# A change to a kernel

A Trainium2 kernel in raw Bass. Each change is traced through the code before it is run; then its result is given, and at the end why.

## The inputs

From the reference program:

~~~python
D_MODEL = 1024
BATCH = 1
SEQ = 256
DEPTH = 2
DEC_BATCH = 8
DEC_SEQ = 1
PAST_LEN = 2048
PAGE_SIZE = 128
D_CONV = D_MODEL // 2
CONV_W = 3
RET_HEADS = 4
RET_DK = 128
RET_DV = 128
D_RET = RET_HEADS * RET_DK
RET_CHUNK = 128
ROPE_BASE = 10000.0
D_FF = 3584
N_EXPERTS = 8
TOP_K = 2
D_EXPERT = 3584
D_PLE = 256
EPS = 1e-6
N_IN = 3 * D_CONV + 4 * D_RET + 2 * D_MODEL
N_DENSE = (DEPTH + 1) // 2
N_MOE = DEPTH // 2
kernel_name = "hybrid_conv_retention_moe_decoder_step"
_drawn_inputs = setup_inputs
def setup_inputs(seed: int = 0) -> dict:
    key = jax.random.key(seed)
    ks = jax.random.split(key, 32)
    f32 = jnp.float32
    nrm = lambda k, shape, scale: jax.random.normal(k, shape, f32) * scale
    gain = lambda k, shape: 1.0 + 0.02 * jax.random.normal(k, shape, f32)
    return {
        "x_prompt": nrm(ks[0], (BATCH, SEQ, D_MODEL), 1.0),
        "x_sample": nrm(ks[1], (DEC_BATCH, DEC_SEQ, D_MODEL), 1.0),
        "state_conv": nrm(ks[2], (DEPTH, DEC_BATCH, CONV_W - 1, D_CONV), 1.0),
        "state_ret": nrm(ks[3], (DEPTH, DEC_BATCH, RET_HEADS, RET_DK, RET_DV), 0.1),
        "p_prompt": nrm(ks[4], (DEPTH, BATCH, SEQ, D_PLE), 1.0),
        "p_sample": nrm(ks[5], (DEPTH, DEC_BATCH, DEC_SEQ, D_PLE), 1.0),
        "norm_mix_g": gain(ks[6], (DEPTH, D_MODEL)),
        "w_in": nrm(ks[7], (DEPTH, D_MODEL, N_IN), D_MODEL ** -0.5),
        "conv_w": nrm(ks[8], (DEPTH, CONV_W, D_CONV), CONV_W ** -0.5),
        "w_conv_out": nrm(ks[9], (DEPTH, D_CONV, D_MODEL), D_CONV ** -0.5),
        "w_ret_out": nrm(ks[10], (DEPTH, RET_HEADS * RET_DV, D_MODEL), (RET_HEADS * RET_DV) ** -0.5),
        "w_o": nrm(ks[11], (DEPTH, D_MODEL, D_MODEL), D_MODEL ** -0.5),
        "norm_ffn_g": gain(ks[12], (DEPTH, D_MODEL)),
        "w_dense_gu": nrm(ks[13], (N_DENSE, D_MODEL, 2 * D_FF), D_MODEL ** -0.5),
        "w_dense_down": nrm(ks[14], (N_DENSE, D_FF, D_MODEL), D_FF ** -0.5),
        "w_router": nrm(ks[15], (N_MOE, D_MODEL, N_EXPERTS), D_MODEL ** -0.5),
        "w_exp_gu": nrm(ks[16], (N_MOE, N_EXPERTS, D_MODEL, 2 * D_EXPERT), D_MODEL ** -0.5),
        "w_exp_down": nrm(ks[17], (N_MOE, N_EXPERTS, D_EXPERT, D_MODEL), D_EXPERT ** -0.5),
        "norm_ple_g": gain(ks[18], (DEPTH, D_MODEL)),
        "w_ple": nrm(ks[19], (DEPTH, D_PLE, D_MODEL), D_PLE ** -0.5),
        "w_ple_gate": nrm(ks[20], (DEPTH, D_MODEL, D_MODEL), D_MODEL ** -0.5),
        "norm_final_g": gain(ks[21], (D_MODEL,)),
    }
def setup_inputs(seed=0):
    import zlib
    import numpy as np
    out = dict(_drawn_inputs(seed))
    spreads = {}
    factors = {'norm_ple_g': 5.186, 'norm_final_g': 2.73}
    for name, (base, spread) in spreads.items():
        noise = np.random.default_rng([zlib.crc32(name.encode()), seed]).standard_normal(out[name].shape)
        drawn = base * np.exp(spread * noise) if base else spread * noise
        out[name] = __import__('jax').numpy.asarray(drawn.astype(out[name].dtype))
    for name, factor in factors.items():
        out[name] = (out[name] * factor).astype(out[name].dtype)
    return out
~~~

## The kernel

This version passes the check below. Parts that the changes do not touch are left out, as marked.

~~~python
import math
import numpy as np
import concourse.bass as bass
from concourse import mybir
from contextlib import ExitStack
D = 1024
SEQ = 256
NB = 8
T = SEQ + NB
KT = D // 128
DC = 512
NH = 4
# ... lines 13 to 15 left out
NE = 8
# ... lines 17 to 22 left out
TT = 88
CH = 2048
RAW, CAST = 6, 3
AHEAD = 2
RING = 3
C_ID, C_ONE, C_CENT = 0, 128, 256
# ... lines 29 to 34 left out
NCONST = C_TRI + TT
# ... lines 36 to 80 left out
ITEMS = 3 * NE
# ... lines 82 to 93 left out
TB = tile_bases()
NORM_OF = {("in", 0): 0, ("ffn", 0): 1, ("ple", 0): 2, ("in", 1): 3, ("ffn", 1): 4, ("ple", 1): 5}
GAIN = {0: 0, 3: 8, 1: 16, 4: 24, 2: 32, 5: 40, 6: 48}
CONVW = 56
def program(nc, A, O):
# ... lines 99 to 102 left out
    with es:
# ... lines 104 to 114 left out
        con = sb("con", [128, NCONST])
# ... lines 116 to 123 left out
        rstd = sb("rstd", [128, T])
# ... lines 125 to 131 left out
        PS = es.enter_context(nc.psum_tensor("PS", [128, 8, 512], F32))
# ... lines 133 to 143 left out
        zt = z[:, :].rearrange("p (t c) -> p t c", c=T)
# ... lines 145 to 172 left out
        yh, yl = xh[:, D:2 * D], xl[:, D:2 * D]
        sel = ph[0:TT, 0:2, :].rearrange("p a t -> p (a t)")[:, 0:384].rearrange("p (i s) -> p i s", i=3)
        selT = pl[:, 0, :]
# ... lines 176 to 191 left out
        tile_ready, tile_taken = sem("tile_ready"), sem("tile_taken")
# ... lines 193 to 195 left out
        pool_chain, dve_chain = sem("pool_chain"), sem("dve_chain")
# ... lines 197 to 217 left out
        psig = sem("psig")
        wr_hi, wr_lo = sem("wr_hi"), sem("wr_lo")
        tok_ready, tokh_done, tokl_done = sem("tok_ready"), sem("tokh_done"), sem("tokl_done")
        logit_ready, route_act, route_dve, rank_ready, routed = (
            sem("logit_ready"), sem("route_act"), sem("route_dve"), sem("rank_ready"), sem("routed"))
# ... lines 223 to 230 left out
        scat_ready, scat_taken, moe_done = sem("scat_ready"), sem("scat_taken"), sem("moe_done")
# ... lines 232 to 234 left out
        sq2_ready, lgT_ready, lgT_done, count_ready = (sem("sq2_ready"), sem("lgT_ready"),
                                                       sem("lgT_done"), sem("count_ready"))
# ... lines 237 to 283 left out
        def _(sp):
# ... lines 285 to 290 left out
            sp.dma_start(con[:, 0:256], A["constants"][:, 0:256]).then_inc(in_id, 16)
# ... lines 292 to 298 left out
            for l in range(DEPTH):
                b = CB[l]
                win = rows(A["w_in"][l], 8)
                if l == 0:
                    for i in range(14):
                        load(b["in"] + i, win[:, :, 256 * i:256 * i + 256])
                        if i == 1:
                            sp.dma_start(con[:, 256:], A["constants"][:, 256:]).then_inc(in_con, 16)
# ... lines 307 to 358 left out
        def _(pool):
            n_chain = [0]
            def link(ins):
                n_chain[0] += 1
                ins.then_inc(pool_chain, 1)
                pool.wait_ge(pool_chain, n_chain[0])
            def squares(norm):
                tiles = {0: 5, 5: 5, 6: 6}.get(norm, KT)
# ... lines 367 to 390 left out
            for l in range(DEPTH):
# ... lines 392 to 405 left out
                pool.wait_ge(tile_taken, t["in"] + 12)
# ... lines 407 to 440 left out
                for j in range(KT):
                    pool.wait_ge(tile_taken, t["ret"] + j + 1)
                    pool.tensor_tensor(zt[:, j, :], zt[:, j, :], zt[:, 16 + j, :], ALU.add).then_inc(m32, 1)
# ... lines 444 to 453 left out
        def dense_act(act, cast, root, split_x):
            b, t = CB[0], TB[0]
            def pair(q, c, tile, turns=0):
                gb = ffn_tiles(q)[0]
                cast(c + AHEAD, turns)
                act.wait_ge(tile_taken, tile + 2 + 12 * turns)
                nc.scalar.activation(gb, gb, ACT.Silu).then_inc(f_silu, 1)
                cast(c + 1 + AHEAD, turns)
# ... lines 462 to 465 left out
            for hf in range(2):
                c0 = b["ffn"] + 22 * hf
                t0 = t[f"gu{hf}"]
                if hf == 0:
                    cast(c0 + AHEAD)
                    root(1)
                    act.wait_ge(tile_taken, t0 + 2)
                    nc.scalar.activation(ffn_tiles(0)[0], ffn_tiles(0)[0], ACT.Silu).then_inc(f_silu, 1)
                    cast(c0 + 1 + AHEAD)
                else:
                    pair(7, c0, t0)
                with act.Fori(0, 2) as it:
                    for q in range(3):
                        pair(7 * hf + 1 + q, c0 + 2 + 2 * q, t0 + 4 + 4 * q, it)
                        hi(7 * hf + q, q, it)
# ... lines 481 to 492 stand in the diff
                if i == 0:
                    root(norm)
                if last and i == 1:
# ... lines 496 to 505 stand in the diff
        def after(eng, sem_, n):
            if not (isinstance(n, int) and n <= 0):
                eng.wait_ge(sem_, n)
        def moe_act(act, cast, root, split_x):
            b = CB[1]["ffn"]
# ... lines 511 to 536 left out
            def full(c, turns, m):
                for s in range(6):
                    cast(c + s + AHEAD, turns)
# ... lines 540 to 543 left out
            def item(it, before):
                t0 = it * MOE_TURNS
                if before is not None:
                    act.wait_ge(y_ready, before + 1)
                    for i in range(2):
                        nc.scalar.activation(yh[:, 512 * i:512 * i + 512], PS[:, i, :], ACT.Copy,
                                             scale=sgate[:, 0:1]).then_inc(yh_done, 1)
                for s in range(4):
                    cast(b + s + AHEAD, t0)
# ... lines 553 to 562 left out
                for s in range(2):
                    cast(b + 40 + s + AHEAD, t0)
            act.wait_ge(routed, 1)
            n = act.value_load(passes[0:1, 0:1], min_val=1, max_val=3)
            last = act.value_load(passes[0:1, 1:2], min_val=NE - 1, max_val=ITEMS - 1)
# ... lines 568 to 570 left out
            with act.Fori(0, last) as before:
                item(before + 1, before)
            act.wait_ge(y_ready, last + 1)
            for i in range(2):
                nc.scalar.activation(yh[:, 512 * i:512 * i + 512], PS[:, i, :], ACT.Copy,
                                     scale=sgate[:, 0:1]).then_inc(yh_done, 1)
            split_x(5)
            ple_act(act, cast, root, split_x, 1, n * (NE * MOE_TURNS))
        def slot_chunk(b, s):
            return (b["conv"] if s < 2 else b["gate"] - 2) + s
        def gate_tile(n):
            return zt[:, 8 + n % 4, :] if n < 8 else zt[:, 8 + n, :]
        @block.scalar
        def _(act):
            def cast(c, turns=0):
                act.wait_ge(raw_landed[c % RAW], 16 * (c // RAW + 1) + 16 * turns)
                if not (isinstance(turns, int) and c + RAW * turns < CAST):
                    act.wait_ge(chunk_begun, RAW * turns + c - CAST + 2)
                nc.scalar.activation(whi[:, c % CAST, :], raw[:, c % RAW, :], ACT.Copy).then_inc(hi_done, 1)
            def split_x(norm, tiles=range(KT)):
                for j in tiles:
                    act.wait_ge(*x_at(norm, j))
                    nc.scalar.activation(xht[:, j, :], x[:, j, :], ACT.Copy,
                                         scale=vec[:, GAIN[norm] + j:GAIN[norm] + j + 1]).then_inc(xh_ready, 1)
# ... lines 595 to 610 left out
            act.wait_ge(tile_taken, 1)
            split_x(0, range(0, 1))
            cast(0)
            split_x(0, range(1, 8))
            cast(1)
            for l in range(DEPTH):
                b, t = CB[l], TB[l]
                mixn = NORM_OF["in", l]
                cast(b["in"] + AHEAD)
                root(mixn)
                for i in range(1, 14):
                    cast(b["in"] + i + AHEAD)
# ... lines 623 to 632 left out
                def sigmoids(s):
                    for n in (2 * s - 4, 2 * s - 3):
                        act.wait_ge(tile_taken, t["gate"] + n + 1)
                        g = gate_tile(n)
                        nc.scalar.activation(g, g, ACT.Sigmoid).then_inc(gsig, 1)
                for s in range(SLOTS):
# ... lines 639 to 659 left out
                    cast(slot_chunk(b, s) + AHEAD)
                    if s > 2:
                        sigmoids(s - 1)
# ... lines 663 to 667 left out
                sigmoids(9)
# ... lines 669 to 672 left out
                def m_round(j):
                    act.wait_ge(m32, 8 * l + j + 1)
                    nc.scalar.activation(frt[:, 8 + j, :], zt[:, j, :], ACT.Copy).then_inc(m_hi, 1)
                def take_pw(j):
                    p = t["pw"] + j
                    act.wait_ge(tile_ready, p + 1)
                    nc.scalar.activation(zt[:, 20 + j, :], PS[:, p % RING, 0:T], ACT.Copy).then_inc(tile_taken, 1)
                for i in range(2):
                    cast(b["ret"] + i + AHEAD)
                    for j in range(4 * i, 4 * i + 4 - i):
                        m_round(j)
                act.wait_ge(tile_taken, t["pw"])
                take_pw(0)
                m_round(7)
                take_pw(1)
                take_pw(2)
                cast(b["pw"] + AHEAD)
                for j in range(3, KT):
# ... lines 691 to 697 stand in the diff
                else:
                    moe_act(act, cast, root, split_x)
            act.wait_ge(stat_ready, 6)
            nc.scalar.activation(frs[:, 0, :], PS[0:TT, 1, 0:3], ACT.Sqrt, bias=epsb[0:TT, :],
# ... lines 702 to 707 left out
        def dense_dve(dve, v, cast, recip, take, split_x):
            b, t = CB[0], TB[0]
            def pair(q, c, p, turns=0, first=False, pos=None):
                gb, ub_, ab = ffn_tiles(q)
                cast(c + AHEAD, turns)
                if first:
                    recip(1)
                for s in range(2):
                    take(p + s, gb[:, s, :], rstd[:, :], turns12=12 * turns)
                if pos is not None:
                    product(q - 1, p - 4, turns)
                cast(c + 1 + AHEAD, turns)
                if pos is not None:
                    rest(q - 1, pos, turns)
                for s in range(2):
                    take(p + 2 + s, ub_[:, s, :], rstd[:, :], turns12=12 * turns)
            def product(q, p, turns=0):
                gb, ub_, ab = ffn_tiles(q)
                dve.wait_ge(f_silu, q + 1 + 3 * turns)
                dve.wait_ge(tile_taken, p + 4 + 12 * turns)
# ... lines 728 to 734 left out
            for hf in range(2):
                c0, t0 = b["ffn"] + 22 * hf, t[f"gu{hf}"]
                pair(7 * hf, c0, t0, first=(hf == 0))
                with dve.Fori(0, 2) as it:
                    for q in range(3):
                        pair(7 * hf + 1 + q, c0 + 2 + 2 * q, t0 + 4 + 4 * q, it, pos=q)
                product(7 * hf + 6, t0 + 24)
# ... lines 742 to 772 stand in the diff
        def moe_dve(dve, v, cast, recip, take, split_x, link, n_chain, newton, more_squares):
            b = CB[1]["ffn"]
            recip_cols = rt[:, 0:3]
            dve.wait_ge(wr_hi, 1)
            v.tensor_tensor(wrl[:, :], wrr[:, :], wrh[:, :].bitcast(F32), ALU.subtract).then_inc(wr_lo, 1)
# ... lines 778 to 782 left out
            link(v.tensor_scalar(rt[:, 232:235], PS[0:TT, 7, 24:27], 1.0 / D, EPS, ALU.mult, ALU.add))
            link(v.reciprocal(rg[:, :, 0], recip_cols))
# ... lines 785 to 793 left out
            mask = rt[:, 150:174].rearrange("p (t e) -> p t e", t=3)
            gm = rt[:, 174:222].rearrange("p (i t e) -> p i t e", i=2, t=3)
            cnt = rt[0:1, 222:232]
            link(v.tensor_tensor(lg, PS[0:TT, 7, 0:24].rearrange("p (t e) -> p t e", t=3),
# ... lines 798 to 808 left out
            link(v.tensor_copy(idf[:, :, :], idx[:, :, :]))
# ... lines 810 to 821 left out
            v.tensor_tensor(mask, eq[:, 0], eq[:, 1], ALU.add).then_inc(route_dve, 1)
# ... lines 823 to 826 left out
            link(v.tensor_scalar(posm[:, :, 0:NE], PS[0:TT, 7, 32:56].rearrange("p (t e) -> p t e", t=3),
                                 10000.0, None, ALU.add))
            link(v.tensor_tensor(posm[:, :, 0:NE], posm[:, :, 0:NE], mask, ALU.mult))
            link(v.tensor_scalar(posm[:, :, 0:NE], posm[:, :, 0:NE], -10000.0, None, ALU.add))
# ... lines 831 to 836 left out
            link(v.tensor_tensor(den, ex[:, :, 0], ex[:, :, 1], ALU.add))
            link(v.reciprocal(rden, den))
            link(v.tensor_tensor(gt, ex, rden.unsqueeze(2).to_broadcast([TT, 3, 2]), ALU.mult))
            for i in range(2):
                link(v.tensor_tensor(gm[:, i], eq[:, i], gt[:, :, i:i + 1].to_broadcast([TT, 3, 8]), ALU.mult))
            for ps in range(3):
# ... lines 843 to 849 stand in the diff
            v.tensor_copy(passes[:, 0:1], cnt[:, 9:10]).then_inc(dve_chain, 1)
            for ps in range(1, 3):
                v.tensor_scalar(posm[:, :, NE * ps:NE * ps + NE], posm[:, :, 0:NE], -128.0 * ps, None,
                                ALU.add).then_inc(dve_chain, 1)
            v.tensor_scalar(posm[:, :, ITEMS:ITEMS + 1], posm[:, :, 0:1], -384.0, None, ALU.add).then_inc(dve_chain, 1)
# ... lines 855 to 863 left out
                    v.tensor_tensor(gl[:, 512 * i:512 * i + 512], PS[:, 5 + i, :],
                                    gh[:, 512 * i:512 * i + 512].bitcast(F32), ALU.subtract).then_inc(gl_done, 1)
            def outputs(it):
                for i in range(2):
                    dve.wait_ge(yh_done, it * 2 + i + 1)
# ... lines 869 to 878 stand in the diff
                v.scalar_tensor_tensor(aam, PS[:, 3, :], srs[:, 0:1], sgm, ALU.mult, ALU.mult).then_inc(aa_done, 1)
            def lo(m):
                dve.wait_ge(aTh_done, m + 1)
                v.tensor_tensor(actT_l, PS[:, 4, :], actT_h.bitcast(F32), ALU.subtract).then_inc(aTl_done, 1)
            def full(c, turns, m):
                for s in range(6):
                    if s == 2:
                        lo(m - 1)
                    cast(c + s + AHEAD, turns)
                    if s == 4:
                        product(m)
            def item(it, before):
                t0 = it * MOE_TURNS
                back = (lambda tiles: scattered(before, tiles)) if before is not None else (lambda tiles: None)
                if before is not None:
                    outputs(before)
                cast(b + AHEAD, t0)
                cast(b + 1 + AHEAD, t0)
# ... lines 897 to 900 left out
                cast(b + 2 + AHEAD, t0)
                back((2, 3))
                cast(b + 3 + AHEAD, t0)
# ... lines 904 to 906 left out
                cast(b + 4 + AHEAD, t0)
                back((6, 7))
                dve.wait_ge(selT_ready, it + 1)
                v.tensor_copy(selT, PS[:, 7, 128:128 + T]).then_inc(selT_done, 1)
                select(slice(1, 2) if before is None else it + 1)
                cast(b + 5 + AHEAD, t0)
                lo(it * 7)
                for s in range(2, 6):
                    cast(b + 4 + s + AHEAD, t0)
# ... lines 916 to 922 left out
                for s in range(2):
                    cast(b + 40 + s + AHEAD, t0)
            dve.wait_ge(routed, 1)
            n = dve.value_load(passes[0:1, 0:1], min_val=1, max_val=3)
            last = dve.value_load(passes[0:1, 1:2], min_val=NE - 1, max_val=ITEMS - 1)
            gathered(0)
            turned(0)
            item(0, None)
# ... lines 931 to 937 stand in the diff
                split_x(40, 5, j)
                if j == 4:
                    more_squares()
            ple_dve(dve, v, cast, recip, take, split_x, 1, n * (NE * MOE_TURNS))
        @block.vector
        def _(dve):
            v = nc.vector
            n_chain = [0]
            def link(ins):
                n_chain[0] += 1
                ins.then_inc(dve_chain, 1)
                dve.wait_ge(dve_chain, n_chain[0])
            def cast(c, turns=0):
                dve.wait_ge(hi_done, RAW * turns + c + 1)
                v.tensor_tensor(wlo[:, c % CAST, :], raw[:, c % RAW, :],
                                whi[:, c % CAST, :].bitcast(F32), ALU.subtract).then_inc(lo_done, 1)
            def split_x(n8, norm, j):
                dve.wait_ge(xh_ready, n8 + j + 1)
                v.scalar_tensor_tensor(xlt[:, j, :], x[:, j, :], vec[:, GAIN[norm] + j:GAIN[norm] + j + 1],
                                       xht[:, j, :].bitcast(F32), ALU.mult, ALU.subtract).then_inc(xl_ready, 1)
            def newton(y, ms, last=None):
                link(v.tensor_tensor(ms, ms, y, ALU.mult))
                link(v.scalar_tensor_tensor(ms, ms, -0.5, y, ALU.mult, ALU.mult))
                if last is None:
                    link(v.scalar_tensor_tensor(y, ms, 1.5, y, ALU.add, ALU.mult))
                else:
                    v.scalar_tensor_tensor(y, ms, 1.5, y, ALU.add, ALU.mult).then_inc(last, 1)
            def more_squares():
                v.tensor_tensor(nwt[:, :], x[:, 5, :], x[:, 5, :], ALU.mult).then_inc(dve_chain, 1)
                n_chain[0] += 1
                for j in (6, 7):
                    link(v.tensor_tensor(sq_root[:, :], x[:, j, :], x[:, j, :], ALU.mult))
                    ins = v.tensor_tensor(nwt[:, :], nwt[:, :], sq_root[:, :], ALU.add)
                    if j == 6:
                        link(ins)
                ins.then_inc(sq2_ready, 1)
            def recip(norm):
                k = turn_of(norm)
                dve.wait_ge(root_ready, k + 1)
                v.tensor_scalar(nwt[:, :], PS[:, 3, 0:T], 1.0 / D, EPS, ALU.mult, ALU.add).then_inc(ms_ready, 1)
                link(v.reciprocal(rstd[:, :], sq_root[:, :]))
                dve.wait_ge(ms_ready, k + 1)
                newton(rstd[:, :], nwt[:, :], rstd_ready)
                dve.wait_ge(rstd_ready, k + 1)
            def take(p, dst, in1, op=ALU.mult, turns12=0):
                dve.wait_ge(tile_ready, p + 1 + turns12)
                v.tensor_tensor(dst, PS[:, p % RING, 0:T], in1, op).then_inc(tile_taken, 1)
            v.memset(epsb[:, :], EPS).then_inc(eps_done, 1)
            dve.wait_ge(tile_ready, 1)
            v.tensor_copy(vec[:, 0:56], PS[:, 0, 0:56]).then_inc(tile_taken, 1)
            for j in range(KT):
                dve.wait_ge(tile_ready, 2 + j)
                v.tensor_copy(x[:, j, :], PS[:, (1 + j) % RING, 0:T]).then_inc(tile_taken, 1)
                dve.wait_ge(tile_taken, 2 + j)
            cast(0)
            for j in range(KT):
                split_x(0, 0, j)
# ... lines 995 to 998 left out
            v.tensor_copy(cst[:, :, :, :].rearrange("p l k c -> p (l k c)"), PS[:, 9 % RING, 0:128]).then_inc(tile_taken, 1)
            cast(1)
            dve.wait_ge(in_con, 16)
            for l in range(DEPTH):
                b, t = CB[l], TB[l]
                mixn = NORM_OF["in", l]
                def w_in(i):
                    cast(b["in"] + i + AHEAD)
                    if i == 0:
                        recip(mixn)
                    for s in range(2):
                        take(t["in"] + 2 * i + s, zt[:, 2 * i + s, :], rstd[:, :])
# ... lines 1011 to 1013 left out
                def rope(X, half, n):
                    def tab(a, lo):
                        return a[lo:lo + 64, :].unsqueeze(1).to_broadcast([64, 4, T])
                    if half == 0:
                        v.tensor_tensor(rtmp[0:64], X[64:128], tab(sin, 64), ALU.mult).then_inc(dve_chain, 1)
                        n_chain[0] += 1
                        link(v.tensor_tensor(rtmp[64:128], X[0:64], tab(sin, 0), ALU.mult))
                    else:
                        link(v.tensor_tensor(X, X, cos.unsqueeze(1).to_broadcast([128, 4, T]), ALU.mult))
                        v.tensor_tensor(X, X, rtmp, ALU.add).then_inc(rope_ready, 1)
                        dve.wait_ge(rope_ready, n)
                old = cst[:, l, :, :].rearrange("p k (b w) -> p k b w", w=2)
                def conv(tap):
                    for j in range(4):
# ... lines 1028 to 1032 left out
                        else:
                            v.scalar_tensor_tensor(yp, ub[:, j, tap:tap + SEQ], w, yp, ALU.mult, ALU.add).then_inc(dve_chain, 1)
# ... lines 1035 to 1053 left out
                def gated(s):
                    for n in (2 * s - 4, 2 * s - 3):
                        dve.wait_ge(gsig, 16 * l + n + 1)
                        v.tensor_tensor(zt[:, n, :], zt[:, n, :], gate_tile(n), ALU.mult).then_inc(a_gated, 1)
                for s in range(SLOTS):
                    if 1 <= s < NH + 1:
                        r = 4 * l + s - 1
                        def state(hf):
                            dve.wait_ge(kv_outer, 2 * r + hf + 1)
                            S = St[r % 2][:, 512 * hf:512 * hf + 512]
                            v.scalar_tensor_tensor(S, S, float(np.float32(GAMMA[s - 1])), PS[:, 7, :],
                                                   ALU.mult, ALU.add).then_inc(s_new, 1)
# ... lines 1066 to 1077 left out
                    if s == 7:
                        dve.wait_ge(groot_ready, l + 1)
                        link(v.reciprocal(gstat[:, 1, :], gstat[:, 0, :]))
                        link(v.tensor_scalar(gstat[:, 0, :], PS[0:TT, 3, 0:12], 1.0 / DK, EPS, ALU.mult, ALU.add))
# ... lines 1082 to 1088 left out
                    cast(slot_chunk(b, s) + AHEAD)
# ... lines 1090 to 1098 left out
                    if s < 2:
                        for j in range(4 * s, 4 * s + 4):
                            p = t["conv"] + j
                            dve.wait_ge(tile_ready, p + 1)
                            v.tensor_copy(zt[:, j, :], PS[:, p % RING, 0:T]).then_inc(tile_taken, 1)
                    else:
                        for n in (2 * s - 4, 2 * s - 3):
                            take(t["gate"] + n, gate_tile(n), rstd[:, :])
                def m_rest(j):
                    dve.wait_ge(m_hi, 8 * l + j + 1)
                    v.tensor_tensor(frt[:, 16 + j, :], zt[:, j, :], frt[:, 8 + j, :].bitcast(F32),
                                    ALU.subtract).then_inc(m_lo, 1)
                dve.wait_ge(a_gated, 8 * (l + 1))
                for i in range(2):
                    for j in range(4 * i, 4 * i + 4):
                        if j % 4 == 2:
                            cast(b["ret"] + i + AHEAD)
                        p = t["ret"] + j
                        rg_ = zt[:, 16 + j, :]
                        dve.wait_ge(gsig, 16 * l + 8 + j + 1)
                        dve.wait_ge(tile_ready, p + 1)
                        v.tensor_tensor(rg_, PS[:, p % RING, 0:T], rg_, ALU.mult).then_inc(tile_taken, 1)
                        if j >= 2:
                            m_rest(j - 2)
                m_rest(6)
                m_rest(7)
                cast(b["pw"] + AHEAD)
                dve.wait_ge(tile_taken, t["o"])
# ... lines 1127 to 1139 stand in the diff
                else:
                    moe_dve(dve, v, cast, recip, take, split_x, link, n_chain, newton, more_squares)
            v.tensor_tensor(nwt[:, :], x[:, 6, :], x[:, 6, :], ALU.mult).then_inc(sq2_ready, 1)
            v.tensor_tensor(sq_root[:, :], x[:, 7, :], x[:, 7, :], ALU.mult).then_inc(sq2_ready, 1)
            dve.wait_ge(root_ready, 6)
            link(v.tensor_scalar(frs[:, 2, :], PS[0:TT, 1, 0:3], 1.0 / D, EPS, ALU.mult, ALU.add))
            link(v.reciprocal(frs[:, 1, :], frs[:, 0, :]))
# ... lines 1147 to 1152 left out
        def x_split(n8):
            return xl_ready, [n8 + k + 1 for k in range(KT)]
        def pw_pe(chunk, l):
            b, t = CB[l], TB[l]
            chunk(b["pw"], t["pw"], 2, 8, ph[:, 2 * l:2 * l + 2, :], pl[:, 2 * l:2 * l + 2, :])
        def ple_pe(pe, chunk, stat, l, turns=0):
            b, t = CB[l], TB[l]
            for i in range(4):
                chunk(b["pg"] + i, t["pg"] + 2 * i, 8, 2, xht, xlt, turns=turns,
# ... lines 1162 to 1165 left out
        def moe_pe(pe, ready, three, chunk, stat):
            mm = nc.tensor.matmul
            b = CB[1]["ffn"]
            pe.wait_ge(wr_lo, 1)
            pe.wait_ge(idr_done, 1)
            for k in range(KT):
                pe.wait_ge(xl_ready, 32 + k + 1)
                ins = three(PS[0:NE, 7, 0:T], wrh[:, 8 * k:8 * k + 8], wrl[:, 8 * k:8 * k + 8],
                            xht[:, k, :], xlt[:, k, :], k == 0, k == KT - 1)
            ins.then_inc(lgT_ready, 1)
            pe.wait_ge(lgT_done, 1)
            for i in range(3):
                nc.tensor.transpose(PS[0:TT, 7, 8 * i:8 * i + 8], lgT[:, TT * i:TT * i + TT], con[0:8, C_ID:C_ID + 8])
            pe.wait_ge(sq_ready, 5)
            for i in range(3):
                ins = mm(PS[0:TT, 7, 24 + i:25 + i], sacc[:, TT * i:TT * i + TT], ones[:, 0:1], start=True, stop=True)
            ins.then_inc(logit_ready, 1)
            def places():
                pe.wait_ge(route_dve, 2)
                mask = rt[:, 150:174].rearrange("p (t e) -> p t e", t=3)
                for i in range(3):
                    for j in range(i + 1):
# ... lines 1188 to 1195 stand in the diff
                    if i > 1:
                        pe.wait_ge(done, i - 1)
                    for k in range(4):
                        ins = mm(PS[0:TT, bank, 128 * k:128 * k + 128],
# ... lines 1200 to 1207 stand in the diff
                    for n, tok in enumerate((htok_h, htok_l)):
                        for i in range(3):
                            ins = mm(PS[:, 5 + h, :], sel[:, i, :], tok[:, i, 512 * h:512 * h + 512],
                                     start=n == 0 and i == 0, stop=n == 1 and i == 2)
# ... lines 1212 to 1219 left out
            def up(c, s, bank, turns, done=None):
                ready(c + s, turns)
                for k in range(4):
# ... lines 1223 to 1225 left out
                    ins = mm(PS[:, bank, :], gh[:, 128 * kk:128 * kk + 128], wh, start=kk == 0, stop=False)
                    if k == 0:
                        ins.then_inc(chunk_begun, 1)
                    mm(PS[:, bank, :], gh[:, 128 * kk:128 * kk + 128], wl, start=False, stop=False)
                    ins = mm(PS[:, bank, :], gl[:, 128 * kk:128 * kk + 128], wh, start=False, stop=kk == 7)
                if s == 1:
                    ins.then_inc(done, 1)
            def down(c, turns, first, last):
                for s in range(2):
                    ready(c + s, turns)
                    for k in range(2):
# ... lines 1237 to 1239 left out
                        for h in range(2):
                            at = 1024 * k + 512 * h
                            wh, wl = whi[:, (c + s) % CAST, at:at + 512], wlo[:, (c + s) % CAST, at:at + 512]
                            ins = mm(PS[:, h, :], ah, wh, start=first and kk == 0, stop=False)
                            if k == 0 and h == 0:
                                ins.then_inc(chunk_begun, 1)
                            mm(PS[:, h, :], ah, wl, start=False, stop=False)
                            ins = mm(PS[:, h, :], al, wh, start=False, stop=last and kk == 3)
                if last:
                    ins.then_inc(y_ready, 1)
            def turn(m):
                pe.wait_ge(aa_done, m + 1)
# ... lines 1252 to 1263 stand in the diff
                up(c + 2, 0, 3, turns)
                up(c + 2, 1, 3, turns, u_rdy)
                pe.wait_ge(aTl_done, m)
                down(c + 4, turns, first, False)
            def item(it, before):
                t0 = it * MOE_TURNS
                back = (lambda tiles: scatter(before, tiles)) if before is not None else (lambda tiles: None)
# ... lines 1271 to 1279 left out
                for i in range(3):
                    ins = mm(PS[:, 7, 0:2 + ITEMS], sel[:, i, :].bitcast(F32), rg[:, i, :], start=i == 0, stop=i == 2)
# ... lines 1282 to 1290 left out
                for i in range(3):
                    ins = mm(PS[:, 7, 128 + TT * i:128 + TT * i + TT], sel[:, i, :], idr[0:TT, 0:TT], start=True, stop=True)
# ... lines 1293 to 1298 left out
                    up(b + 10, 1, 2, t0 + j, g_ready)
                    rest(b + 10, t0 + j, it * 7 + 2 + j, False)
                after(pe, scat_taken, it * 8)
                gather(it + 1)
                turn(it * 7 + 6)
# ... lines 1304 to 1310 stand in the diff
            turn_operands(0)
            pe.wait_ge(routed, 1)
            n = pe.value_load(passes[0:1, 0:1], min_val=1, max_val=3)
            last = pe.value_load(passes[0:1, 1:2], min_val=NE - 1, max_val=ITEMS - 1)
            item(0, None)
# ... lines 1316 to 1322 stand in the diff
        def _(pe):
            mm = nc.tensor.matmul
            def ready(c, turns=0):
                pe.wait_ge(lo_done, RAW * turns + c + 1)
            def free(p, turns12=0):
                if p >= RING:
                    pe.wait_ge(tile_taken, p - RING + 1 + turns12)
                return PS[:, p % RING, 0:T]
            def three(out, wh, wl, ah, al, first, last, begins=False):
                ins = mm(out, wh, ah, start=first, stop=False)
                if begins:
                    ins.then_inc(chunk_begun, 1)
                mm(out, wh, al, start=False, stop=False)
                return mm(out, wl, ah, start=False, stop=last)
# ... lines 1337 to 1350 left out
            def stat(norm):
# ... lines 1352 to 1355 left out
                if shared:
                    pe.wait_ge(sq2_ready, 1 + norm // 5)
                    mm(PS[:, 3, 0:T], ones, nwt[:, :], start=True, stop=False)
                mm(PS[:, 3, 0:T], ones, sacc[:, :], start=not shared, stop=True).then_inc(stat_ready, 1)
            pe.wait_ge(in_id, 16)
            pe.wait_ge(in_vec, 64)
            nc.tensor.transpose(PS[:, 0, 0:56], vrow, con[0:56, C_ID:C_ID + 56]).then_inc(tile_ready, 1)
            pe.wait_ge(in_x, 48)
            for j in range(KT):
                out = free(1 + j)
                for i in range(3):
                    ins = nc.tensor.transpose(out[:, TT * i:TT * i + TT], xtok[:, i, 128 * j:128 * j + 128],
                                              con[0:TT, C_ID:C_ID + TT])
# ... lines 1369 to 1371 left out
            nc.tensor.transpose(PS[:, 9 % RING, 128:152], wrow, con[0:24, C_ID:C_ID + 24])
            for l in range(DEPTH):
                for k in range(4):
                    ins = nc.tensor.transpose(PS[:, 9 % RING, (4 * l + k) * 16:(4 * l + k) * 16 + 16],
                                              crow[:, l, 128 * k:128 * k + 128], con[0:16, C_ID:C_ID + 16])
            ins.then_inc(tile_ready, 1)
            for l in range(DEPTH):
                b, t = CB[l], TB[l]
# ... lines 1380 to 1384 left out
                if l == 0:
                    pe.wait_ge(in_p, 64)
                    for j in range(4):
                        for i in range(3):
                            ins = nc.tensor.transpose(PS[:, 4 + j, TT * i:TT * i + TT], ptok[:, i, 128 * j:128 * j + 128],
                                                      con[0:TT, C_ID:C_ID + TT])
# ... lines 1391 to 1394 left out
                pe.wait_ge(ms_ready, turn_of(NORM_OF["in", l]) + 1)
# ... lines 1396 to 1401 left out
                pe.wait_ge(tile_taken, t["in"] + 24)
                for s in range(SLOTS):
# ... lines 1404 to 1439 left out
                    if s < NH:
# ... lines 1441 to 1444 left out
                        mm(PS[:, 4, 256:384], Kt[:, s, 128:256], Qt[:, s, 128:256], start=True, stop=True).then_inc(score_ready, 1)
# ... lines 1446 to 1493 left out
            pe.wait_ge(gdiag_done, KT)
            pe.wait_ge(ms_ready, 5)
            pe.wait_ge(tile_taken, TB[1]["pg"] + 8)
# ... lines 1497 to 1531 left out
~~~

## The check

Each version is built for the chip and then run in the instruction-level simulator with its race detector on. The run must end, and the outputs must be finite and agree with the reference within bounds. A version can fail by a data race, a semaphore race, a deadlock, NaN or inf, wrong values, a read of memory that it has not written, or a refusal by the build. The simulator fills memory that was never written with NaN and refuses most reads of bytes that still belong to an earlier tile. The race detector takes semaphore waits and drains, with what follows from them, as order. Queue order serves between TensorE's matmuls and transposes, except in the row-tile case below; on another engine it does not order a compute instruction's write after an earlier compute instruction's read, whatever the distance. It also counts as data races, when nothing orders them, two engines on one PSUM bank and 32-partition quadrant, reads included; two matmuls from different row tiles of one tiling mode into one bank and quadrant; and two Pool instructions in which different Q7 cores both read or both write the same 16 partitions, the cores being counted from each operand's start partition. A wait on an engine's compute instruction covers its earlier compute instructions. Most reads of SBUF or PSUM bytes last written under another tensor's name are refused, padding included.

## Change 1, to the kernel above

~~~diff
--- before.py
+++ after.py
@@ -481,12 +481,17 @@
                 hi(7 * hf + 6, 6)
                 for i in range(8):
                     cast(c0 + 14 + i + AHEAD)
-                    if hf == 1:
-                        split_x(2, (i,))
+                    if hf == 1 and i > 0:
+                        split_x(2, (i - 1,))
+            split_x(2, (7,))
         def ple_act(act, cast, root, split_x, l, turns=0):
             b, t = CB[l], TB[l]
             last = l == DEPTH - 1
             norm = NORM_OF["ple", l]
+            def sigmoids(i):
+                for j in (2 * i, 2 * i + 1):
+                    act.wait_ge(tile_taken, t["pg"] + j + 1)
+                    nc.scalar.activation(zt[:, 8 + j, :], zt[:, 8 + j, :], ACT.Sigmoid).then_inc(psig, 1)
             for i in range(4):
                 if not (last and i + AHEAD >= 4):
                     cast(b["pg"] + i + AHEAD, turns)
@@ -496,10 +501,9 @@
                     for k in range(KT):
                         nc.scalar.activation(gdiag[:, k, :], ident, ACT.Copy,
                                              scale=vec[:, GAIN[6] + k:GAIN[6] + k + 1]).then_inc(gdiag_done, 1)
-                for s in range(2):
-                    j = 2 * i + s
-                    act.wait_ge(tile_taken, t["pg"] + j + 1)
-                    nc.scalar.activation(zt[:, 8 + j, :], zt[:, 8 + j, :], ACT.Sigmoid).then_inc(psig, 1)
+                if i > 0:
+                    sigmoids(i - 1)
+            sigmoids(3)
             if not last:
                 act.wait_ge(tile_ready, t["pg"] + 8)
                 split_x(3)
@@ -691,7 +695,8 @@
                     take_pw(j)
                 for i in range(4):
                     cast(b["o"] + i + AHEAD)
-                    split_x(NORM_OF["ffn", l], (2 * i, 2 * i + 1))
+                    split_x(NORM_OF["ffn", l], range(max(2 * i - 1, 0), 2 * i + 1))
+                split_x(NORM_OF["ffn", l], (7,))
                 if l == 0:
                     dense_act(act, cast, root, split_x)
                     ple_act(act, cast, root, split_x, 0)
@@ -742,31 +747,34 @@
                 rest(7 * hf + 6, 6)
                 for i in range(8):
                     cast(c0 + 14 + i + AHEAD)
+                    if hf == 1 and i > 0:
+                        split_x(16, 2, i - 1)
                     p = t[f"down{hf}"] + i
                     dve.wait_ge(tile_ready, p + 1)
                     v.tensor_tensor(x[:, i, :], PS[:, p % RING, 0:T], x[:, i, :], ALU.add).then_inc(tile_taken, 1)
                     dve.wait_ge(tile_taken, p + 1)
-                    if hf == 1:
-                        split_x(16, 2, i)
+            split_x(16, 2, 7)
         def ple_dve(dve, v, cast, recip, take, split_x, l, turns=0):
             b, t = CB[l], TB[l]
             last = l == DEPTH - 1
-            for i in range(4):
-                if not (last and i + AHEAD >= 4):
-                    cast(b["pg"] + i + AHEAD, turns)
-                if i == 0:
-                    recip(NORM_OF["ple", l])
-                for s in range(2):
-                    j = 2 * i + s
-                    take(t["pg"] + j, zt[:, 8 + j, :], rstd[:, :])
-                for s in range(2):
-                    j = 2 * i + s
+            def add(i):
+                for j in (2 * i, 2 * i + 1):
                     n = 8 * l + j
                     dve.wait_ge(psig, n + 1)
                     v.tensor_tensor(zt[:, 8 + j, :], zt[:, 20 + j, :], zt[:, 8 + j, :], ALU.mult).then_inc(pprod, 1)
                     dve.wait_ge(pprod, n + 1)
                     v.tensor_tensor(x[:, j, :], x[:, j, :], zt[:, 8 + j, :], ALU.add).then_inc(x_ready, 1)
                     dve.wait_ge(x_ready, n + 1)
+            for i in range(4):
+                if not (last and i + AHEAD >= 4):
+                    cast(b["pg"] + i + AHEAD, turns)
+                if i == 0:
+                    recip(NORM_OF["ple", l])
+                take(t["pg"] + 2 * i, zt[:, 8 + 2 * i, :], rstd[:, :])
+                if i > 0:
+                    add(i - 1)
+                take(t["pg"] + 2 * i + 1, zt[:, 9 + 2 * i, :], rstd[:, :])
+            add(3)
             if not last:
                 for j in range(KT):
                     split_x(24, 3, j)
@@ -843,7 +851,7 @@
                 v.tensor_tensor(rg[:, :, 2 + NE * ps:2 + NE * ps + NE], gm[:, 0], gm[:, 1], ALU.add).then_inc(dve_chain, 1)
             n_chain[0] += 3
             dve.wait_ge(count_ready, 1)
-            link(v.max(cnt[:, 0:8], PS[0:1, 7, 64:72]))
+            link(v.max(cnt[:, 0:8], PS[0:1, 0, 0:8]))
             link(v.tensor_scalar(cnt[:, 8:9], cnt[:, 0:1], 128.5, 1.0, ALU.is_gt, ALU.add))
             link(v.scalar_tensor_tensor(cnt[:, 9:10], cnt[:, 0:1], 256.5, cnt[:, 8:9], ALU.is_gt, ALU.add))
             v.tensor_scalar(passes[:, 1:2], cnt[:, 9:10], float(NE), -1.0, ALU.mult, ALU.add).then_inc(dve_chain, 1)
@@ -869,10 +877,10 @@
                     v.scalar_tensor_tensor(yl[:, 512 * i:512 * i + 512], PS[:, i, :], sgate[:, 0:1],
                                            yh[:, 512 * i:512 * i + 512].bitcast(F32),
                                            ALU.mult, ALU.subtract).then_inc(yl_done, 1)
-            def scattered(it, tiles):
+            def scattered(it, tiles, banks=(5, 6)):
                 for j in tiles:
                     dve.wait_ge(scat_ready, it * 8 + j + 1)
-                    v.tensor_tensor(x[:, j, :], PS[:, 5 + j % 2, 0:T], x[:, j, :], ALU.add).then_inc(scat_taken, 1)
+                    v.tensor_tensor(x[:, j, :], PS[:, banks[j % len(banks)], 0:T], x[:, j, :], ALU.add).then_inc(scat_taken, 1)
             def product(m):
                 dve.wait_ge(u_rdy, m + 1)
                 dve.wait_ge(sg_done, m + 1)
@@ -931,7 +939,7 @@
             with dve.Fori(0, last) as before:
                 item(before + 1, before)
             outputs(last)
-            scattered(last, range(KT))
+            scattered(last, range(KT), (5, 6, 2, 3))
             dve.wait_ge(scat_taken, last * 8 + 8)
             dve.nop().then_inc(moe_done, 1)
             for j in range(KT):
@@ -1127,13 +1135,16 @@
                 fn = NORM_OF["ffn", l]
                 for i in range(4):
                     cast(b["o"] + i + AHEAD)
+                    if i > 0:
+                        split_x(8 * (1 + 3 * l), fn, 2 * i - 1)
                     for j in (2 * i, 2 * i + 1):
                         p = t["o"] + j
                         dve.wait_ge(tile_ready, p + 1)
                         v.tensor_tensor(x[:, j, :], PS[:, p % RING, 0:T], x[:, j, :], ALU.add).then_inc(tile_taken, 1)
                         dve.wait_ge(tile_taken, p + 1)
-                    for j in (2 * i, 2 * i + 1):
-                        split_x(8 * (1 + 3 * l), fn, j)
+                        if j % 2 == 0:
+                            split_x(8 * (1 + 3 * l), fn, j)
+                split_x(8 * (1 + 3 * l), fn, 7)
                 if l == 0:
                     dense_dve(dve, v, cast, recip, take, split_x)
                     ple_dve(dve, v, cast, recip, take, split_x, 0)
@@ -1188,8 +1199,9 @@
                         ins = mm(PS[0:TT, 7, 32 + 8 * i:40 + 8 * i], tri if j == i else con[0:TT, C_ONE:C_ONE + TT],
                            mask[:, j, :], start=j == 0, stop=j == i)
                 ins.then_inc(rank_ready, 1)
+                pe.wait_ge(tile_taken, TB[1]["o"] + 8)
                 for j in range(3):
-                    ins = mm(PS[0:TT, 7, 64:72], con[0:TT, C_ONE:C_ONE + TT], mask[:, j, :], start=j == 0, stop=j == 2)
+                    ins = mm(PS[0:TT, 0, 0:8], con[0:TT, C_ONE:C_ONE + TT], mask[:, j, :], start=j == 0, stop=j == 2)
                 ins.then_inc(count_ready, 1)
             for i in range(6):
                 for (src, bank, done) in ((xht, 3 + i % 2, tokh_done), (xlt, 5 + i % 2, tokl_done)):
@@ -1200,8 +1212,7 @@
                                  src[:, 4 * (i % 2) + k, TT * (i // 2):TT * (i // 2) + TT], idr[:, :],
                                  start=True, stop=True)
                     ins.then_inc(tok_ready, 1)
-                if i == 4:
-                    places()
+            places()
             def gather(it):
                 pe.wait_ge(sel_ready, it * 3 + 3)
                 for h in range(2):
@@ -1252,12 +1263,13 @@
                 for k in range(4):
                     ins = nc.tensor.transpose(PS[:, 4, 128 * k:128 * k + 128], aam[:, 128 * k:128 * k + 128], ident)
                 ins.then_inc(aT_ready, 1)
-            def scatter(it, tiles):
+            def scatter(it, tiles, banks=(5, 6)):
                 for j in tiles:
-                    if j >= 2:
-                        pe.wait_ge(scat_taken, it * 8 + j - 1)
-                    mm(PS[:, 5 + j % 2, 0:T], yh[:, 128 * j:128 * j + 128], selT, start=True, stop=False)
-                    mm(PS[:, 5 + j % 2, 0:T], yl[:, 128 * j:128 * j + 128], selT, start=False, stop=True).then_inc(scat_ready, 1)
+                    out = PS[:, banks[j % len(banks)], 0:T]
+                    if j >= len(banks):
+                        pe.wait_ge(scat_taken, it * 8 + j - len(banks) + 1)
+                    mm(out, yh[:, 128 * j:128 * j + 128], selT, start=True, stop=False)
+                    mm(out, yl[:, 128 * j:128 * j + 128], selT, start=False, stop=True).then_inc(scat_ready, 1)
             def rest(c, turns, m, first):
                 turn(m - 1)
                 pe.wait_ge(aa_done, m)
@@ -1304,7 +1316,6 @@
                 turn_operands(it + 1)
                 pe.wait_ge(aTl_done, it * 7 + 7)
                 down(b + 40, t0, False, True)
-            pe.wait_ge(tile_taken, TB[1]["o"] + 8)
             pe.wait_ge(tokh_done, 6)
             pe.wait_ge(tokl_done, 6)
             gather(0)
@@ -1316,7 +1327,7 @@
             with pe.Fori(0, last) as before:
                 item(before + 1, before)
             pe.wait_ge(yl_done, last * 2 + 2)
-            scatter(last, range(KT))
+            scatter(last, range(KT), (5, 6, 2, 3))
             pe.wait_ge(moe_done, 1)
             ple_pe(pe, chunk, stat, 1, n * (NE * MOE_TURNS))
         @block.tensor
~~~

### Trace

**Step 1. Hunks in order.**
- H1, `dense_act`: for hf 1 the ACT split of x tile i moves to round i+1, and tile 7 goes after the loop. Touches xht, xh_ready.
- H2/H3, `ple_act`: sigmoids of pair i move to round i+1. Touches zt[8+j], psig.
- H4, ACT "o" phase: splits become {0}, {1,2}, {3,4}, {5,6}, {7}.
- H5, `dense_dve`: matching delay of xlt.
- H6, `ple_dve`: `add(i - 1)` sits between the two takes of round i. Touches x, pprod, x_ready.
- H7/H11: the count moves from bank 7 columns 64:72 to bank 0 columns 0:8, behind a wait on tile_taken.
- H8/H9/H13/H16: the last scatter uses banks 5, 6, 2, 3.
- H10: DVE "o" phase splits are interleaved.
- H12: `places()` moves from after i == 4 to after i == 5.
- H14/H15: the tile_taken wait before `tokh_done` goes away.

**Step 2. Dense down, ACT against DVE.** Does the delay form a cycle? ACT round i runs cast(c0+16+i). Its wait is chunk_begun >= c-CAST+2 = c0+15+i, so chunk c0+14+i has begun. That chunk is down tile i. It needs its lo part (DVE round i-2) and down tile i-3 taken (DVE round i-3). ACT then splits tile i-1, whose x was added in DVE round i-1. DVE round i waits for hi_done (ACT round i), then xh_ready for tile i-1 (ACT round i), then takes tile i. First trip: i=0 has no split on either side. Middle, i=4: ACT needs tile 1 taken and x[3] updated, both from earlier DVE rounds. Last, i=7: split 6, then split 7 after the loop on both engines. Every dependence points to an earlier round or from ACT to DVE within one. The closing split is at the `for hf` level, so it runs once; xh_ready still gets eight increments, and DVE's 16+j+1 matches. DVE reads x[i-1] after `dve.wait_ge(tile_taken, p + 1)` of the previous round.

**Step 3. "o" phase.** DVE round i: cast, split 2i-1, take 2i, split 2i, take 2i+1. The split order is 0, 1, 2, ..., 7, the same as on ACT. Can DVE, holding tile 2i+1 untaken while it waits for xh_ready of 2i, starve ACT? ACT round i needs chunk o+i begun, which means tile 2i-3 taken, and then tile 2i taken. For i=1 that is tile o+2, taken before DVE's split 2. For i=3 it is tile 3 for the chunk, then tile 6. There is no dependence on tile 2i+1. For l=1 the base is 8*(1+3) = 32, which matches PE's `xl_ready, 32 + k + 1`.

Is xlt[0] now written too early, while PE still reads "o" operands? The old code already wrote it after two tiles, while six further tiles used every k. If xlt were such an operand, that order would already have been a conflict. The new point adds no protected reader, since every "o" tile reads the same operand set.

**Step 4. PLE.** DVE round i: cast(pg+i+2), take 2i, add(i-1), take 2i+1. add(i-1) waits for psig of tiles 2i-2 and 2i-1, given by ACT round i `sigmoids(i - 1)` after its cast. That cast needs chunk pg+i begun, hence tile 2i-3 taken, from DVE round i-2. The sigmoids need tiles 2i-2 and 2i-1 taken, from DVE round i-1. At i=1, tiles 0 and 1 were taken in round 0. At i=3 for l=0, cast(pg+5) needs chunk pg+3 begun, so tile 3 taken, in round 1. The tail runs sigmoids(3) against add(3). For the last layer fewer casts only loosen this.

PE writes tile 2i+1 into its bank once tile 2i-2 is taken, and that was in round i-1. Bytes: take writes zt[8+2i] or zt[9+2i], while add touches zt[8+2i-2] and zt[8+2i-1], so they are disjoint. Within add, pprod and x_ready waits order the same-engine pairs. For l=0 ACT rewrites xht only after tile_ready pg+8.

**Step 5. Count in bank 0.** Who last touched bank 0? The ring (banks 0 to 2), through "o" tile 7. `pe.wait_ge(tile_taken, TB[1]["o"] + 8)` covers all ring reads, and DVE has passed that point already, so no cycle arises. The group is start at j=0 and stop at j=2, on 88 partitions and 8 columns; DVE reads row 0, which has been written, after `count_ready`. The next writer of bank 0 is `down` with h=0, after `pe.wait_ge(routed, 1)` and `value_load(passes...)`. The passes values are computed from cnt through links behind the max. Between the count and the `routed` wait PE writes banks 5 and 6 (gather and operands). The max has one PSUM input and keeps its form, so it is legal. The removed later wait on tile_taken is subsumed by the same value in `places()`.

**Step 6. Moving `places()`.** Could i=5 block? It waits for tokh_done >= 4 and tokl_done >= 4, where the old place needed only 3. If DVE waited for rank_ready before its fourth low copy, this would deadlock. The relevant lines (810 to 821, 823 to 826) are left out. There is evidence, though. In the old code the count matmuls wrote bank 7 after rank_ready, while DVE read `PS[0:TT, 7, 32:56]` before waiting for count_ready. The check counts that as a bank conflict unless some wait on a later PE instruction preceded the read. Apart from count_ready, the printed later PE signals are the i=5 tok_ready increments, 11 and 12. The passing version therefore points to the token copies being reached before the rank read, so the fourth copy also precedes it. That fits moving the count out of bank 7 now that it follows those signals. ACT's part is unseen, and `places()` itself waits only for route_dve and tile_taken.

Does the new order endanger bank 7? The count no longer writes there. The next bank 7 write, the table matmul in `item(0)`, follows `pe.wait_ge(routed, 1)`. DVE does not rewrite mask (rt 150:174) in the printed lines; gm and cnt use 174:232. This closes by the `routed` wait.

**Step 7. Four-bank scatter.** Banks on PE: j=0..7 give 5, 6, 2, 3, 5, 6, 2, 3. DVE uses the same expression. With two banks, j >= 2 waits for it*8+j-1, as before. With four, j=4 waits for last*8+1 (tile 0 taken) and j=7 for last*8+4. Banks 2 and 3 at j=2 and 3: bank 3 was read by DVE's product, and bank 2 is the gate bank, whose ACT consumer gives `sg_done`, awaited in product. PE's `yl_done, last * 2 + 2` wait covers DVE's earlier products, and through them ACT's gate work. Afterwards PE's PLE chunks use banks 0 to 2 and stat uses bank 3, both after `pe.wait_ge(moe_done, 1)`, which follows `scat_taken, last * 8 + 8`. Banks 0 and 1, read by outputs, are untouched.

**Step 8. Weighing.** No printed line yields a fault. The riskiest new access is the count in bank 0, closed by the tile_taken wait before it and the `routed` wait after the max. The remaining risk is a deadlock at i=5 from unseen DVE or ACT order, which the bank 7 argument makes unlikely. The forecast is a pass.

Verdict before the run: it passes the check (chance of passing: 86 in 100).

### Result

The version passed the check.

## Why change 1 passed

A near version failed with a data race:

~~~text
PsumBankConflict: PSUM bank conflict (core 0): DVE READ(PS) and the earlier PE WRITE(PS) both use PSUM bank 7, partitions 0-31, and nothing orders them: the earlier instruction is PE instruction #5546 and engine DVE is only synchronized with PE instructions through #5543.
Prior Instruction I-9314 :  PE Matmult out=[dt.float32@PS_set+3648:[[4096, 88], [1, 8]]] in=[dt.float32@z_set+1766:[[7392, 88], [1, 8]], dt.float32@con_set+128:[[2168, 88], [1, 88]]] start_tensor_calc=False stop_tensor_calc=True tile_size=(128, 128) tile_position=(0, 0)  update:S[count_ready]++1
[cut]
~~~

From that version to this one:

~~~diff
--- before.py
+++ after.py
@@ -852,5 +852,5 @@
             n_chain[0] += 3
             dve.wait_ge(count_ready, 1)
-            link(v.max(cnt[:, 0:8], PS[0:1, 7, 64:72]))
+            link(v.max(cnt[:, 0:8], PS[0:1, 0, 0:8]))
             link(v.tensor_scalar(cnt[:, 8:9], cnt[:, 0:1], 128.5, 1.0, ALU.is_gt, ALU.add))
             link(v.scalar_tensor_tensor(cnt[:, 9:10], cnt[:, 0:1], 256.5, cnt[:, 8:9], ALU.is_gt, ALU.add))
@@ -1200,6 +1200,7 @@
                            mask[:, j, :], start=j == 0, stop=j == i)
                 ins.then_inc(rank_ready, 1)
+                pe.wait_ge(tile_taken, TB[1]["o"] + 8)
                 for j in range(3):
-                    ins = mm(PS[0:TT, 7, 64:72], con[0:TT, C_ONE:C_ONE + TT], mask[:, j, :], start=j == 0, stop=j == 2)
+                    ins = mm(PS[0:TT, 0, 0:8], con[0:TT, C_ONE:C_ONE + TT], mask[:, j, :], start=j == 0, stop=j == 2)
                 ins.then_inc(count_ready, 1)
             for i in range(6):
@@ -1316,5 +1317,4 @@
                 pe.wait_ge(aTl_done, it * 7 + 7)
                 down(b + 40, t0, False, True)
-            pe.wait_ge(tile_taken, TB[1]["o"] + 8)
             pe.wait_ge(tokh_done, 6)
             pe.wait_ge(tokl_done, 6)
~~~

The easiest place to break was routing. PE signals `rank_ready` and then issues three count matmuls, in the near version with no wait between. DVE reads `PS[0:TT, 7, 32:56]` before its `dve.wait_ge(count_ready, 1)`.

In the near version the count was still in `PS[0:TT, 7, 64:72]`. The message names that write: `PS_set+3648` is 7*512 + 64, and it updates `count_ready`. DVE was synchronized through #5543, which fits the last rank matmul, and #5546 is then the third count matmul. The message as shown gives no text for the DVE read; it is likely the rank read, the last printed bank 7 read before the `count_ready` wait. Disjoint columns do not help: the message and the PSUM skill page both count bank and quadrant.

Here the count goes to `PS[0:TT, 0, 0:8]`, and `v.max` reads it there. `pe.wait_ge(tile_taken, TB[1]["o"] + 8)` now precedes it, so the last ring reads of bank 0 are over. `pe.wait_ge(routed, 1)` precedes the next printed write of bank 0, in `down`.

In the old kernel `places()` came after i == 4, with the i = 5 token matmuls and their `tok_ready` behind the count. A DVE wait on those likely covered it; no such wait is in the printed lines.

On a chip. No chip run of this version is shown, and a pass in the simulator leaves that open.

The trace in hindsight. The forecast was right. Steps 5 and 6 decided it: bank 0 is free by the `tile_taken` wait, and, with no other wait added, the count left in bank 7 behind `rank_ready` conflicts with DVE's read once it follows the last `tok_ready`. The near version's message confirms that conflict. Step 6 inferred DVE's token-copy order from left-out lines; the passing run settles that i = 5 does not deadlock and that neither the new rounds nor the four-bank scatter conflicts in the simulator. Step 3's claim about the "o" operands and step 7's about ACT's gate work also rested on lines not printed.

To carry over. When a group of matmuls is moved past later signalling work on PE, check each write issued after a semaphore increment against the reader that the increment releases, by PSUM bank and quadrant rather than by column. If the write moves to another bank, find the wait that ends that bank's earlier reads.
